# RWKV time-mix units in flight raised, with the shared SBUF slot counts rebalanced

A Trainium2 kernel in Tile, reviewed for correctness before it was run.

## The reference

~~~python
import jax, jax.numpy as jnp
from jax import lax
import numpy as np
D_MODEL = 1024
BATCH = 1
SEQ = 1024
DEPTH = 2
N_MIXERS = 4
GROUP_W = D_MODEL // N_MIXERS
HEAD_DIM = 64
N_HEADS = GROUP_W // HEAD_DIM
NORM_EPS = 1e-6
RWKV_W_RANK = 32
RWKV_A_RANK = 32
RWKV_G_RANK = 64
RWKV_GN_EPS = 64e-5
SB_BLOCK = 128
ML_CHUNK = 64
ML_CONV = 4
GATE_CAP = 15.0
DSA_BLOCK = 128
IDX_HEADS = 4
IDX_DIM = 32
TOPK_MAX = 256
ROPE_THETA = 10000.0
N_GROUPS = 4
EXP_PER_GROUP = 8
N_EXPERTS = N_GROUPS * EXP_PER_GROUP
EXPERT_FF = D_MODEL // 2
TOP_IN_GROUP = 2
MOE_BLOCK = 128
A_SIZES = (GROUP_W, GROUP_W, GROUP_W, RWKV_W_RANK, RWKV_A_RANK, RWKV_G_RANK)
B_SIZES = (GROUP_W, GROUP_W, GROUP_W)
C_SIZES = (GROUP_W, GROUP_W, GROUP_W, GROUP_W, N_HEADS, N_HEADS)
D_SIZES = (GROUP_W, HEAD_DIM, HEAD_DIM, IDX_HEADS * IDX_DIM, IDX_DIM, IDX_HEADS)
A_COLS = sum(A_SIZES)
B_COLS = sum(B_SIZES)
C_COLS = sum(C_SIZES)
D_COLS = sum(D_SIZES)
P_TOTAL = A_COLS + B_COLS + C_COLS + D_COLS
kernel_name = "hymba_style_rwkv7_stickbreak_mlstm_dsa_hmoe"
F32 = jnp.float32
def split_cols(t, sizes):
    return jnp.split(t, [int(i) for i in np.cumsum(sizes)[:-1]], axis=-1)
def rms_norm(x, g):
    xf = x.astype(F32)
    y = xf * lax.rsqrt(jnp.mean(xf * xf, -1, keepdims=True) + NORM_EPS)
    return (y * g.astype(F32)).astype(x.dtype)
def rope(x, pos):
    half = x.shape[-1] // 2
    inv = ROPE_THETA ** (-jnp.arange(half, dtype=F32) / half)
    ang = pos.astype(F32)[:, None] * inv[None, :]
    cos = jnp.cos(ang)[None, :, None, :]
    sin = jnp.sin(ang)[None, :, None, :]
    xf = x.astype(F32)
    x1, x2 = xf[..., :half], xf[..., half:]
    return jnp.concatenate([x1 * cos - x2 * sin, x2 * cos + x1 * sin], -1).astype(x.dtype)
def token_shift(p, mu):
    prev = jnp.pad(p, ((0, 0), (1, 0), (0, 0)))[:, :-1]
    return p + (prev - p) * mu
def causal_dwconv(x, w, b):
    ch = x.shape[-1]
    y = lax.conv_general_dilated(x, w[:, None, :].astype(x.dtype), window_strides=(1,),
                                 padding=((w.shape[0] - 1, 0),),
                                 dimension_numbers=('NWC', 'WIO', 'NWC'), feature_group_count=ch)
    return y + b
def rwkv7_time_mix(p, mu, w0, w2, a0, a2, g2, k_k, k_a, r_k, ln_g, ln_b):
    B, S, _ = p.shape
    H, d = N_HEADS, HEAD_DIM
    p = token_shift(p, mu)
    r, k, v, wd, ad, gd = split_cols(p, A_SIZES)
    w = -jax.nn.softplus(-(w0 + jnp.tanh(wd) @ w2)) - 0.5
    decay = jnp.exp(-jnp.exp(w.astype(F32)))
    a = jax.nn.sigmoid(a0 + ad @ a2)
    g = jax.nn.sigmoid(gd) @ g2
    kk = (k * k_k).astype(F32).reshape(B, S, H, d)
    kk = kk / jnp.maximum(jnp.sqrt(jnp.sum(kk * kk, -1, keepdims=True)), 1e-12)
    k = k * (1 + (a - 1) * k_a)
    heads = lambda t: t.astype(F32).reshape(B, S, H, d)
    r_h, k_h, v_h, w_h, a_h = heads(r), heads(k), heads(v), heads(decay), heads(a)
    def step(state, inp):
        rt, wt, kt, vt, kkt, at = inp
        sa = jnp.einsum('bhvk,bhk->bhv', state, -kkt)
        state = (state * wt[:, :, None, :] + sa[..., None] * (kkt * at)[:, :, None, :]
                 + vt[..., None] * kt[:, :, None, :])
        return state, jnp.einsum('bhvk,bhk->bhv', state, rt)
    xs = tuple(jnp.moveaxis(t, 1, 0) for t in (r_h, w_h, k_h, v_h, kk, a_h))
    _, y = lax.scan(step, jnp.zeros((B, H, d, d), F32), xs)
    y = jnp.moveaxis(y, 0, 1)
    mean = jnp.mean(y, -1, keepdims=True)
    var = jnp.mean(jnp.square(y - mean), -1, keepdims=True)
    y = (y - mean) * lax.rsqrt(var + RWKV_GN_EPS) * ln_g.astype(F32).reshape(H, d) + ln_b.astype(F32).reshape(H, d)
    bonus = jnp.sum(r_h * k_h * r_k.astype(F32).reshape(H, d), -1, keepdims=True) * v_h
    y = (y + bonus).reshape(B, S, GROUP_W) * g.astype(F32)
    return y.astype(p.dtype)
def stick_breaking_attn(q, k, v):
    B, S, H, d = q.shape
    scale = d ** -0.5
    outs = []
    for i in range(S // SB_BLOCK):
        q0 = i * SB_BLOCK
        kl = q0 + SB_BLOCK
        z = jnp.einsum('bqhd,bkhd->bhqk', q[:, q0:kl], k[:, :kl]).astype(F32) * scale
        t_idx = q0 + jnp.arange(SB_BLOCK)[:, None]
        s_idx = jnp.arange(kl)[None, :]
        mask = s_idx < t_idx
        log1m = jnp.where(mask, jax.nn.log_sigmoid(-z), 0.0)
        cs = jnp.cumsum(log1m, -1)
        log_a = jax.nn.log_sigmoid(z) + cs[..., -1:] - cs
        att = jnp.where(mask, jnp.exp(log_a), 0.0)
        outs.append(jnp.einsum('bhqk,bkhd->bqhd', att.astype(v.dtype), v[:, :kl]))
    return jnp.concatenate(outs, 1)
def mlstm_chunkwise(q, k, v, log_i, log_f):
    B, S, H, d = q.shape
    L = ML_CHUNK
    nc = S // L
    def to_chunks(t):
        t = t.reshape((B, nc, L, H) + t.shape[3:])
        return jnp.moveaxis(jnp.moveaxis(t, 3, 2), 1, 0)
    causal = jnp.tril(jnp.ones((L, L), bool))
    def chunk(carry, inp):
        c_st, n_st, m_st = carry
        qc, kc, vc, li, lf = inp
        b = jnp.cumsum(lf, -1)
        dmat = jnp.where(causal, b[..., :, None] - b[..., None, :] + li[..., None, :], -jnp.inf)
        g_inter = b + m_st[..., None]
        m_t = jnp.maximum(g_inter, jnp.max(dmat, -1))
        s_inter = jnp.exp(g_inter - m_t)
        sqk = jnp.einsum('bhtd,bhsd->bhts', qc, kc) * jnp.exp(dmat - m_t[..., None])
        num = s_inter[..., None] * jnp.einsum('bhvd,bhtd->bhtv', c_st, qc) + jnp.einsum('bhts,bhsv->bhtv', sqk, vc)
        den = s_inter * jnp.einsum('bhd,bhtd->bht', n_st, qc) + jnp.sum(sqk, -1)
        h = num / jnp.maximum(jnp.abs(den), jnp.exp(-m_t))[..., None]
        b_last = b[..., -1]
        dec = b_last[..., None] - b + li
        m_new = jnp.maximum(b_last + m_st, jnp.max(dec, -1))
        wk = jnp.exp(dec - m_new[..., None])
        s_old = jnp.exp(b_last + m_st - m_new)
        c_st = s_old[..., None, None] * c_st + jnp.einsum('bhs,bhsv,bhsd->bhvd', wk, vc, kc)
        n_st = s_old[..., None] * n_st + jnp.einsum('bhs,bhsd->bhd', wk, kc)
        return (c_st, n_st, m_new), h
    init = (jnp.zeros((B, H, d, d), F32), jnp.zeros((B, H, d), F32), jnp.zeros((B, H), F32))
    _, hs = lax.scan(chunk, init, tuple(to_chunks(t) for t in (q, k, v, log_i, log_f)))
    hs = jnp.moveaxis(jnp.moveaxis(hs, 0, 1), 2, 3)
    return hs.reshape(B, S, H, d)
def mlstm_mix(p, conv_w, conv_b, ig_b, fg_b, norm_g):
    B, S, _ = p.shape
    H, d = N_HEADS, HEAD_DIM
    qk = jax.nn.silu(causal_dwconv(p[..., :2 * GROUP_W], conv_w, conv_b))
    q, k = qk[..., :GROUP_W], qk[..., GROUP_W:]
    _, _, v, o, ig, fg = split_cols(p, C_SIZES)
    cap = lambda t: GATE_CAP * jnp.tanh(t / GATE_CAP)
    log_i = cap((ig + ig_b).astype(F32))
    log_f = jax.nn.log_sigmoid(cap((fg + fg_b).astype(F32)))
    heads = lambda t: t.astype(F32).reshape(B, S, H, d)
    h = mlstm_chunkwise(heads(q), heads(k) * d ** -0.5, heads(v), log_i, log_f)
    h = rms_norm(h, norm_g.reshape(H, d)).reshape(B, S, GROUP_W)
    return (jax.nn.sigmoid(o.astype(F32)) * h).astype(p.dtype)
def dsa_attn(q, k, v, qi, ki, wi):
    B, S, H, d = q.shape
    n_sel = min(TOPK_MAX, S // 4)
    gather = jax.vmap(lambda t, ix: t[ix])
    outs = []
    for i in range(S // DSA_BLOCK):
        q0 = i * DSA_BLOCK
        q1 = q0 + DSA_BLOCK
        kl = min(S, max(q1, n_sel))
        adm = jnp.arange(kl)[None, :] <= (q0 + jnp.arange(DSA_BLOCK))[:, None]
        sc = jnp.einsum('bqhe,bke->bqhk', qi[:, q0:q1], ki[:, :kl]).astype(F32)
        idx_score = jnp.einsum('bqh,bqhk->bqk', wi[:, q0:q1].astype(F32), jax.nn.relu(sc))
        idx_score = jnp.where(adm, idx_score, -jnp.inf)
        vals, sel = lax.top_k(idx_score, n_sel)
        valid = jnp.isfinite(vals)
        ks = gather(k[:, :kl], sel)
        vs = gather(v[:, :kl], sel)
        logits = jnp.einsum('bqhd,bqnd->bhqn', q[:, q0:q1], ks).astype(F32) * d ** -0.5
        logits = jnp.where(valid[:, None], logits, -jnp.inf)
        prob = jax.nn.softmax(logits, -1)
        outs.append(jnp.einsum('bhqn,bqnd->bqhd', prob.astype(v.dtype), vs))
    return jnp.concatenate(outs, 1)
def hier_moe(h, wg, bg, we, be, w1, w3, w2):
    B, S, D = h.shape
    N = B * S
    hf = h.reshape(N, D)
    g_prob = jax.nn.softmax((hf @ wg).astype(F32) + bg, -1)
    g_p, g_idx = lax.top_k(g_prob, 1)
    e_logits = ((hf @ we).astype(F32) + be).reshape(N, N_GROUPS, EXP_PER_GROUP)
    e_logits = jnp.take_along_axis(e_logits, g_idx[:, :, None], axis=1)[:, 0]
    e_p, e_idx = lax.top_k(jax.nn.softmax(e_logits, -1), TOP_IN_GROUP)
    gate = g_p * e_p / jnp.sum(e_p, -1, keepdims=True)
    expert = g_idx * EXP_PER_GROUP + e_idx
    n_asg = N * TOP_IN_GROUP
    flat_e = expert.reshape(n_asg)
    flat_tok = jnp.repeat(jnp.arange(N, dtype=jnp.int32), TOP_IN_GROUP)
    flat_w = gate.reshape(n_asg)
    order = jnp.argsort(flat_e)
    se = flat_e[order]
    counts = jnp.bincount(flat_e, length=N_EXPERTS)
    start = jnp.cumsum(counts) - counts
    pad_counts = (counts + MOE_BLOCK - 1) // MOE_BLOCK * MOE_BLOCK
    pad_end = jnp.cumsum(pad_counts)
    pad_start = pad_end - pad_counts
    slot = pad_start[se] + jnp.arange(n_asg) - start[se]
    n_blocks = -(-n_asg // MOE_BLOCK) + N_EXPERTS
    n_slots = n_blocks * MOE_BLOCK
    slot_tok = jnp.full((n_slots,), N, jnp.int32).at[slot].set(flat_tok[order])
    slot_w = jnp.zeros((n_slots,), F32).at[slot].set(flat_w[order])
    blk_start = jnp.arange(n_blocks) * MOE_BLOCK
    blk_e = jnp.minimum(jnp.sum(pad_end[None, :] <= blk_start[:, None], 1), N_EXPERTS - 1)
    h_pad = jnp.concatenate([hf, jnp.zeros((1, D), hf.dtype)], 0)
    def run_block(args):
        tok, e, wt = args
        xb = h_pad[tok]
        y = (jax.nn.silu(xb @ w1[e]) * (xb @ w3[e])) @ w2[e]
        return y * wt[:, None].astype(y.dtype)
    yb = lax.map(run_block, (slot_tok.reshape(n_blocks, MOE_BLOCK), blk_e,
                             slot_w.reshape(n_blocks, MOE_BLOCK)))
    out = jnp.zeros((N + 1, D), yb.dtype).at[slot_tok].add(yb.reshape(n_slots, D))[:N]
    return out.reshape(B, S, D)
def setup_inputs(seed: int = 0) -> dict:
    key = jax.random.key(seed)
    ks = iter(jax.random.split(key, 64))
    nrm = lambda shape, s: jax.random.normal(next(ks), shape, F32) * s
    L = DEPTH
    D = D_MODEL
    return {
        "x": nrm((BATCH, SEQ, D), 1.0),
        "c": nrm((BATCH, D), 1.0),
        "ada_w": nrm((L, D, 6 * D), 0.3 * D ** -0.5),
        "ada_b": nrm((L, 6 * D), 0.02),
        "norm1_g": 1.0 + nrm((L, D), 0.1),
        "norm2_g": 1.0 + nrm((L, D), 0.1),
        "w_in": nrm((L, D, P_TOTAL), D ** -0.5),
        "rk_mu": jax.random.uniform(next(ks), (L, A_COLS), F32),
        "rk_w0": nrm((L, GROUP_W), 0.5),
        "rk_w2": nrm((L, RWKV_W_RANK, GROUP_W), 0.5 * RWKV_W_RANK ** -0.5),
        "rk_a0": nrm((L, GROUP_W), 0.5),
        "rk_a2": nrm((L, RWKV_A_RANK, GROUP_W), 0.5 * RWKV_A_RANK ** -0.5),
        "rk_g2": nrm((L, RWKV_G_RANK, GROUP_W), RWKV_G_RANK ** -0.5),
        "rk_kk": 0.85 + nrm((L, GROUP_W), 0.1),
        "rk_ka": 1.0 + nrm((L, GROUP_W), 0.1),
        "rk_rk": nrm((L, GROUP_W), 0.1),
        "rk_ln_g": 1.0 + nrm((L, GROUP_W), 0.1),
        "rk_ln_b": nrm((L, GROUP_W), 0.02),
        "sb_norm_g": 1.0 + nrm((L, GROUP_W), 0.1),
        "ml_conv_w": nrm((L, ML_CONV, 2 * GROUP_W), ML_CONV ** -0.5),
        "ml_conv_b": nrm((L, 2 * GROUP_W), 0.02),
        "ml_ig_b": -1.0 + nrm((L, N_HEADS), 0.5),
        "ml_fg_b": 3.0 + nrm((L, N_HEADS), 0.5),
        "ml_norm_g": 1.0 + nrm((L, GROUP_W), 0.1),
        "ds_qn_g": 1.0 + nrm((L, HEAD_DIM), 0.1),
        "ds_kn_g": 1.0 + nrm((L, HEAD_DIM), 0.1),
        "ds_out_g": 1.0 + nrm((L, GROUP_W), 0.1),
        "w_out": nrm((L, N_MIXERS * GROUP_W, D), (N_MIXERS * GROUP_W) ** -0.5),
        "moe_wg": nrm((L, D, N_GROUPS), D ** -0.5),
        "moe_bg": nrm((L, N_GROUPS), 0.01),
        "moe_we": nrm((L, D, N_EXPERTS), D ** -0.5),
        "moe_be": nrm((L, N_EXPERTS), 0.01),
        "moe_w1": nrm((L, N_EXPERTS, D, EXPERT_FF), D ** -0.5),
        "moe_w3": nrm((L, N_EXPERTS, D, EXPERT_FF), D ** -0.5),
        "moe_w2": nrm((L, N_EXPERTS, EXPERT_FF, D), EXPERT_FF ** -0.5),
    }
def reference(x, c, ada_w, ada_b, norm1_g, norm2_g, w_in, rk_mu, rk_w0, rk_w2, rk_a0, rk_a2, rk_g2,
              rk_kk, rk_ka, rk_rk, rk_ln_g, rk_ln_b, sb_norm_g, ml_conv_w, ml_conv_b, ml_ig_b, ml_fg_b,
              ml_norm_g, ds_qn_g, ds_kn_g, ds_out_g, w_out, moe_wg, moe_bg, moe_we, moe_be,
              moe_w1, moe_w3, moe_w2):
    B, S, _ = x.shape
    H, d = N_HEADS, HEAD_DIM
    pos = jnp.arange(S)
    c_act = jax.nn.silu(c)
    for l in range(DEPTH):
        mod = (c_act @ ada_w[l] + ada_b[l])[:, None, :]
        sh1, sc1, gt1, sh2, sc2, gt2 = jnp.split(mod, 6, axis=-1)
        h = rms_norm(x, norm1_g[l]) * (1 + sc1) + sh1
        p = h @ w_in[l]
        pA, pB, pC, pD = split_cols(p, (A_COLS, B_COLS, C_COLS, D_COLS))
        yA = rwkv7_time_mix(pA, rk_mu[l], rk_w0[l], rk_w2[l], rk_a0[l], rk_a2[l], rk_g2[l],
                            rk_kk[l], rk_ka[l], rk_rk[l], rk_ln_g[l], rk_ln_b[l])
        qb, kb, vb = (t.reshape(B, S, H, d) for t in split_cols(pB, B_SIZES))
        yB = rms_norm(stick_breaking_attn(qb, kb, vb), sb_norm_g[l].reshape(H, d)).reshape(B, S, GROUP_W)
        yC = mlstm_mix(pC, ml_conv_w[l], ml_conv_b[l], ml_ig_b[l], ml_fg_b[l], ml_norm_g[l])
        qd, kd, vd, qi, ki, wi = split_cols(pD, D_SIZES)
        qd = rope(rms_norm(qd.reshape(B, S, H, d), ds_qn_g[l]), pos)
        kd = rope(rms_norm(kd[:, :, None, :], ds_kn_g[l]), pos)[:, :, 0]
        qi = rope(qi.reshape(B, S, IDX_HEADS, IDX_DIM), pos)
        ki = rope(ki[:, :, None, :], pos)[:, :, 0]
        wi = wi * (IDX_HEADS ** -0.5 * IDX_DIM ** -0.5)
        yD = rms_norm(dsa_attn(qd, kd, vd, qi, ki, wi), ds_out_g[l].reshape(H, d)).reshape(B, S, GROUP_W)
        y = jnp.concatenate([yA, yB, yC, yD], -1) @ w_out[l]
        x = x + gt1 * y
        h = rms_norm(x, norm2_g[l]) * (1 + sc2) + sh2
        x = x + gt2 * hier_moe(h, moe_wg[l], moe_bg[l], moe_we[l], moe_be[l], moe_w1[l], moe_w3[l], moe_w2[l])
    return x
_drawn_inputs = setup_inputs
def setup_inputs(seed=0):
    import zlib
    import numpy as np
    out = dict(_drawn_inputs(seed))
    spreads = {}
    factors = {'rk_w0': 4.035,
     'rk_w2': 8.0,
     'rk_a0': 2.879,
     'rk_a2': 3.43,
     'rk_kk': 8.0,
     'rk_ka': 5.775,
     'rk_rk': 2.893,
     'rk_ln_g': 6.322,
     'rk_ln_b': 8.0,
     'sb_norm_g': 4.169,
     'ml_conv_b': 8.0,
     'ml_ig_b': 8.0,
     'ml_norm_g': 6.484,
     'ds_qn_g': 6.852,
     'ds_kn_g': 7.119,
     'ds_out_g': 3.748,
     'moe_bg': 8.0,
     'moe_be': 8.0}
    for name, (base, spread) in spreads.items():
        noise = np.random.default_rng([zlib.crc32(name.encode()), seed]).standard_normal(out[name].shape)
        drawn = base * np.exp(spread * noise) if base else spread * noise
        out[name] = __import__('jax').numpy.asarray(drawn.astype(out[name].dtype))
    for name, factor in factors.items():
        out[name] = (out[name] * factor).astype(out[name].dtype)
    return out
~~~

## The kernel before

This version passed the check below.

Parts that the change does not touch are left out, as marked.

~~~python
import math
from contextlib import ExitStack
import numpy as np
import concourse.bass as bass
import concourse.tile as tile
from concourse import mybir
from concourse._compat import with_exitstack
F32 = mybir.dt.float32
F32R = mybir.dt.float32r
BF16 = mybir.dt.bfloat16
I32 = mybir.dt.int32
U32 = mybir.dt.uint32
U16 = mybir.dt.uint16
AF = mybir.ActivationFunctionType
ALU = mybir.AluOpType
AX = mybir.AxisListType
PSUM = bass.MemoryType.PSUM
DRAM = bass.MemoryType.DRAM
P = 128
S = 1024
D = 1024
NT = 8
L_LAYERS = 2
SLOT = 1056
NEG = -1.0e30
A0, B0, C0, D0 = 0, 896, 1664, 2696
PTOT = 3244
TABLE = {AF.Exp: 6, AF.Ln: 6, AF.Sigmoid: 2, AF.Tanh: 2, AF.Silu: 18}
PSB = {"pj": 3, "a": 2, "b": 3}
PARAM_ROWS = [("mu", 7), ("w0", 2), ("a0", 2), ("kk", 2), ("ka", 2), ("rk", 2), ("lng", 2), ("lnb", 2),
              ("sbg", 2), ("cw", 16), ("cb", 4), ("mlg", 2), ("dsg", 2), ("n1", 8), ("n2", 8)]
PARAM_OFF = {}
# ... lines 33 to 36 left out
NPARAM = _o
CONST_COLS = {}
# ... lines 39 to 71 left out
CONSTS = const_table()
NCONST = CONST_COLS["lev"][0]
class K:
    def __init__(self, ctx, tc, nbig, nmed, consts_dram):
        self.tc, self.nc, self.n = tc, tc.nc, 0
        self.ctx = ctx
        self.bigp = ctx.enter_context(tc.tile_pool(name="big", bufs=nbig))
        self.medp = ctx.enter_context(tc.tile_pool(name="med", bufs=nmed))
        self.cp = ctx.enter_context(tc.tile_pool(name="cp", bufs=1))
        self.sp = ctx.enter_context(tc.tile_pool(name="sp", bufs=2))
        self.ps = ctx.enter_context(tc.tile_pool(name="ps", bufs=1, space=PSUM))
        self.cst = self.cp.tile([P, NCONST], F32, name="cst")
# ... lines 84 to 86 left out
        self.lev = self.cp.tile([P, 384], BF16, name="levb")
# ... lines 88 to 93 left out
    def big(self, name, cols=SLOT, dt=F32):
        t = self.bigp.tile([P, cols], dt, tag="big", name=self.uid(name))
        return t
    def small(self, name, cols, bufs=2, dt=F32, parts=P):
        if cols > 160:
            return self.medp.tile([parts, cols], dt, tag="med", name=self.uid(name))
        return self.sp.tile([parts, cols], dt, tag=f"s_{name}", name=self.uid(name), bufs=bufs)
    def med(self, name, cols=512, dt=F32):
        return self.small(name, cols, dt=dt)
    def psum(self, tag, cols=512):
        return self.ps.tile([P, cols], F32, tag=tag, name=self.uid(tag), bufs=PSB[tag])
# ... lines 105 to 132 left out
    def rsqrt(self, out, x):
        V = self.nc.vector
# ... lines 135 to 141 left out
    def order(self, later, earlier, how=mybir.DependencyClass.NoSync):
        self.tc.add_manual_dep(later, earlier.name, mybir.DependencyInfo(how, mybir.DependencyReason.DATA),
# ... lines 144 to 151 left out
WAIT = -1.0
# ... lines 153 to 185 left out
HALF = 512
class Rwkv:
# ... lines 188 to 218 left out
    def prep(self, ct, hf):
        k, nc, pc = self.k, self.k.nc, self.pc
        V, G = nc.vector, nc.gpsimd
# ... lines 222 to 285 left out
    def unit(self, ct, hf, nb, own):
        k, nc, j = self.k, self.k.nc, self.job[ct, hf]
        V, G = nc.vector, nc.gpsimd
# ... lines 289 to 302 left out
        for h in range(2):
            hs = ch[h]
            pm = k.psum("pj", 256).rearrange("p (x t) -> p x t", x=4)
            for x, src in ((0, be), (2, ka)):
                for c in ch:
                    k.mm(pm[c, x:x + 2], src[hs, 128 * nb + c.start:128 * nb + c.stop], ar[hs, :, c])
            V.tensor_tensor(mp[:, h], pm, mk, op=ALU.mult)
        yield
        two = lambda x: x.rearrange("p (h t) -> p h t", h=2)
        ml, w1 = [two(w[:, 128 * i:128 * i + 128]) for i in range(2)], two(ra[:, 256:384])
        tt = w[:, 256:512].rearrange("p (x h t) -> p x h t", x=2, h=2)
        l2, one = mp[:, :, 0, :], k.c("rep64").unsqueeze(1).to_broadcast([P, 2, 64])
        lv = lambda i: k.lev[:, 64 * i:64 * i + 64].unsqueeze(1).to_broadcast([P, 2, 64])
        V.tensor_tensor(tt[:, 1], l2, lv(0), op=ALU.mult)
        V.tensor_tensor(tt[:, 1], tt[:, 1], one, op=ALU.add)
        for i in range(2):
            G.tensor_tensor(ml[i], l2, lv(i + 1), op=ALU.mult)
        def chunks(*jobs):
            for h in range(2):
                for out, a, b in jobs:
                    for c in ch:
                        k.mm(out[c, h], a[c, h], b[c, h])
        pT = two(k.psum("b", 128))
        for h in range(2):
            for c in ch:
                k.mm(pT[c, h], tt[c, 1, h], k.c("rep64")[c])
        k.act(tt[:, 0], pT)
        yield
        for i in range(5):
            last = i == 4
            pw = two(k.psum("b", 128))
            chunks((pw, ml[i % 2], tt[:, 0]))
            k.act(w1, pw)
            if i < 3:
                G.tensor_tensor(ml[i % 2], l2, lv(i + 3), op=ALU.mult)
            pT = k.psum("pj", 256).rearrange("p (x h t) -> p x h t", x=2, h=2)
            chunks(*[(pT[:, 0], tt[:, 1], w1)] * (not last), (pT[:, 1], w1, tt[:, 1]))
            if last:
                V.tensor_tensor(tt[:, 1], pT[:, 1], tt[:, 1], op=ALU.add)
            else:
                V.tensor_tensor(tt, pT, tt, op=ALU.add)
            yield
        pn = two(k.psum("b", 128))
        chunks((pn, mp[:, :, 2, :], two(bkv[:, 2, :])))
        V.tensor_copy(rh[:, :, 1, :], pn)
        pu = two(k.psum("b", 256))
        chunks((pu, tt[:, 1], two(ra[:, 0:256])))
        k.act(au.rearrange("p h x c -> p h (x c)"), pu)
        yield
        rp = k.small("rp", 128, bufs=3)
        pys = [k.psum("pj", 128) for _ in ch]
        for x, (a, b, st, sp) in enumerate(((au[:, :, 0, :], 1, True, True), (au[:, :, 1, :], 1, True, False),
                                            (two(bkv[:, 2, :]), 3, False, True))):
            for c, py in zip(ch, pys):
                for h in range(2):
                    o = 64 * min(x, 1)
                    k.mm(py[ch[h], o:o + 64], a[c, h], mp[c, h, b, :], start=st, stop=sp)
        for c, py in zip(ch, pys):
            V.tensor_tensor(rp[:, c], py[:, 0:64], ar[:, 1, c], op=ALU.add)
            k.act(y[:, 128 * nb + c.start:128 * nb + c.stop], py[:, 64:128])
        gt, hs_ = k.small("gt", 128, bufs=3), k.small("hf", 128, bufs=3)
        for c, js in enumerate(ch):
            pg = k.psum("b", 128)
            for h in range(2):
                hs = ch[h]
                k.mm(pg[hs, 0:64], au[js, h, 0, :], bkv[js, 0, hs])
                k.mm(pg[hs, 64:128], bkv[js, 0, hs], au[js, h, 1, :], stop=False)
                k.mm(pg[hs, 64:128], bkv[js, 1, hs], bkv[js, 2, hs], start=False)
            V.tensor_tensor(gt[:, js], pg[:, 0:64], k.c("rep64"), op=ALU.add)
            k.act(hs_[:, js], pg[:, 64:128], scale=j["F"][:, 2 * nb + c:2 * nb + c + 1])
        yield
        s = self.s.get(ct)
        if nb == 0 and hf:
            s1 = k.small("st", 64, bufs=4)
            V.tensor_scalar(s1, s, j["e0"], None, op0=ALU.mult)
            s = s1
        py = k.psum("b", 128)
        for c in range(2):
            js = slice(64 * c, 64 * c + 64)
            if s is not None:
                for h in range(2):
                    hs = slice(64 * h, 64 * h + 64)
                    k.mm(py[hs, js], s[hs], rp[hs, js])
            if hf and nb == 3 and c:
                break
            s1 = k.small("st", 64, bufs=4)
            if s is None:
                V.tensor_copy(s1, hs_[:, js])
            else:
                p = k.psum("b", 64)
                for h in range(2):
                    hs = slice(64 * h, 64 * h + 64)
                    k.mm(p[hs], gt[hs, js], s[hs])
                V.scalar_tensor_tensor(s1, p, j["F"][:, 2 * nb + c:2 * nb + c + 1], hs_[:, js],
                                       op0=ALU.mult, op1=ALU.add)
            s = s1
        self.s[ct] = s
        lo = 64 if nb == 0 and hf == 0 else 0
        V.tensor_tensor(y[:, 128 * nb + lo:128 * nb + 128], y[:, 128 * nb + lo:128 * nb + 128], py[:, lo:128], op=ALU.add)
        yield
    def out(self, ct, hf, part):
        k, pc, j = self.k, self.pc, self.job[ct, hf]
        t = slice(256 * part, 256 * part + 256)
        y, V = self.y[ct, hf][:, t], k.nc.vector
        pm = k.psum("b", 256)
        k.mm(pm, k.c("blk64"), y)
        V.scalar_tensor_tensor(y, pm, -1.0 / 64, y, op0=ALU.mult, op1=ALU.add)
        sq = k.med("sqh", 256)
        k.act(sq, y, AF.Square, scale=0.125)
        pv = k.psum("b", 256)
        k.mm(pv, k.c("blk64"), sq)
        k.act(sq, pv, AF.Ln, bias=self.eps)
        k.act(sq, sq, AF.Exp, scale=-0.5)
        V.scalar_tensor_tensor(sq, y, pc("lng", ct), sq, op0=ALU.mult, op1=ALU.mult)
        V.scalar_tensor_tensor(sq, sq, pc("lnb", ct), j["bon"][:, t], op0=ALU.add, op1=ALU.add)
        pg = k.psum("b", 256)
        k.mm(pg, self.lw[64:128, 128 * ct:128 * ct + 128], j["gd"][64:128, t])
        V.tensor_tensor(y, sq, pg, op=ALU.mult)
        self.done.add((ct, hf, part))
        yield
    def run(self, width=3):
        self.job = {}
        jobs = [(ct, hf) for hf in range(2) for ct in range(2)]
        yield from self.prep(*jobs[0])
        units = [(ct, 0, nb) for ct in range(2) for nb in range(4)] + [(ct, 1, nb) for nb in range(4) for ct in range(2)]
        ahead = {(0, 0, 1): jobs[1], (1, 0, 0): jobs[2], (1, 0, 2): jobs[3]}
        live, side = [], []
        k = self.k
        free = [(k.med("ra"), k.med("bkv", 384), k.med("mp"), k.med("tl")) for _ in range(width)]
        while units or live or side:
            while units and len(live) < width and units[0][:2] in self.job and "bon" in self.job[units[0][:2]]:
                u = units.pop(0)
                own = free.pop(0)
                live.append((u, self.unit(*u, own), own))
                if u in ahead:
                    side.append(self.prep(*ahead[u]))
            for it in list(live):
                try:
                    next(it[1])
                    yield
                except StopIteration:
                    live.remove(it)
                    free.append(it[2])
                    if it[0][2] % 2:
                        side.append(self.out(*it[0][:2], it[0][2] // 2))
            for g in list(side):
                try:
                    next(g)
                    yield
                except StopIteration:
                    side.remove(g)
def head_norm(k, y, g, extra=None, eps=None):
    V = k.nc.vector
    sq = k.med("sqh")
    k.act(sq, y, AF.Square, scale=0.125)
    pv = k.psum("b")
    k.mm(pv, k.c("blk64"), sq, stop=extra is None)
    if extra is not None:
        k.mm(pv, extra[0], extra[1], start=False)
    k.act(sq, pv, AF.Ln, bias=eps)
    k.act(sq, sq, AF.Exp, scale=-0.5)
    V.scalar_tensor_tensor(y, y, g, sq, op0=ALU.mult, op1=ALU.mult)
def values(k, i, ats, v):
    py = k.psum("b", 128)
    for b in range(i + 1):
        for h, at in enumerate(ats):
            hs = slice(64 * h, 64 * h + 64)
            k.mm(py[hs], v(b, hs), at[:, 128 * b:128 * b + 128], start=b == 0, stop=b == i)
    return py
class Stick:
    def __init__(self, k, pc):
        self.k, self.pc = k, pc
        self.qk, self.y, self.done = {}, {}, set()
    def unit(self, i, h, ats, own):
        k, nc = self.k, self.k.nc
        V, G = nc.vector, nc.gpsimd
        q, kt = self.qk[i // 4, h // 2]
        q = q[:, 512 * (h % 2) + 128 * (i % 4):512 * (h % 2) + 128 * (i % 4) + 128]
        kl = 128 * (i + 1)
        z, e = own
        for o in range(0, kl, 512):
            n = min(512, kl - o)
            pz = k.psum("a", n)
            k.mm(pz, q, kt[h % 2][0][:, o:o + n], stop=False)
            k.mm(pz, q, kt[h % 2][1][:, o:o + n], start=False)
            V.tensor_scalar(z[:, o:o + n], pz, 40.0, None, op0=ALU.min)
        k.act(e[:, :kl], z[:, :kl], AF.Exp)
        k.act(e[:, :kl], e[:, :kl], AF.Ln, bias=1.0)
        yield
        dg = slice(kl - 128, kl)
        G.tensor_tensor(e[:, dg], e[:, dg], k.c("sl"), op=ALU.mult)
        V.tensor_tensor_scan(e[:, :kl][:, ::-1], e[:, :kl][:, ::-1], e[:, :kl][:, ::-1], initial=0.0,
                             op0=ALU.add, op1=ALU.bypass)
        V.tensor_tensor(z[:, :kl], z[:, :kl], e[:, :kl], op=ALU.subtract)
        k.act(z[:, :kl], z[:, :kl], AF.Exp)
        G.tensor_tensor(z[:, dg], z[:, dg], k.c("sl"), op=ALU.mult)
        yield
        at = e
        for o in range(0, kl, 512):
            n = min(512, kl - o)
            pt = k.psum("a", n)
            for b in range(n // 128):
                k.tr(pt[:, 128 * b:128 * b + 128], z[:, o + 128 * b:o + 128 * b + 128])
            k.ev(at[:, o:o + n], pt)
        ats.append(at)
        yield
    def run(self, tk, l):
        k = self.k
        groups = [(f, ct) for f in range(2) for ct in range(2)]
        own = [(k.big("z"), k.big("e")) for _ in range(3)]
        self.load(tk, l, *groups[0])
        for g, (f, ct) in enumerate(groups):
            if g > 1:
                self.load(tk, l, f, ct)
            n = 4 * f + 4
            self.v = k.big("sv", 128 * n).rearrange("p (n c) -> p n c", n=n)
            k.nc.sync.dma_start(self.v, tk.pk[l][0:128 * n, 128 * ct:128 * ct + 128].rearrange("(n p) c -> p n c", p=P))
            y = k.med("yb")
            self.y[ct, f] = y
            for i in range(4 * f, 4 * f + 4):
                if i == 2 and g == 0:
                    self.load(tk, l, *groups[1])
                ats = []
                gens = [self.unit(i, 2 * ct + h, ats, own[(2 * i + h) % 3]) for h in range(2)]
                while gens:
                    for n in list(gens):
                        try:
                            next(n)
                            yield
                        except StopIteration:
                            gens.remove(n)
                py = values(k, i, ats, lambda b, hs: self.v[:, b, hs])
                yield
                k.ev(y[:, 128 * (i % 4):128 * (i % 4) + 128], py)
            head_norm(k, y, self.pc("sbg", ct), eps=self.eps)
            self.done.add((ct, f))
            yield
    def load(self, tk, l, f, ct):
        k = self.k
        rows = lambda j, h, x: tk.rows(l, "b", 4 * x + j)[64 * h:64 * h + 64]
        dma = lambda t, src: k.nc.sync.dma_start(t.bitcast(F32), src)
# ... lines 544 to 558 left out
class Mlstm:
# ... lines 560 to 565 left out
    def take_t(self, j, h, ps):
        k, nc = self.k, self.k.nc
        V, G = nc.vector, nc.gpsimd
# ... lines 569 to 587 left out
    def gates(self):
        k, nc = self.k, self.k.nc
        V = nc.vector
# ... lines 591 to 644 left out
    def chunk(self, c):
        k, nc = self.k, self.k.nc
        V = nc.vector
# ... lines 648 to 701 left out
    def finish(self, f):
        k, nc = self.k, self.k.nc
        V = nc.vector
# ... lines 705 to 738 left out
    def tanh(self):
        self.k.act(self.gt, self.gt, AF.Tanh, scale=1.0 / 15)
    def run(self):
        k = self.k
        yield from self.gates()
# ... lines 744 to 750 left out
TOPK = 256
class Dsa:
# ... lines 753 to 782 left out
    def i_later(self, i, ps):
        k = self.k
        V = k.nc.vector
# ... lines 786 to 831 left out
    def score(self, i):
        k, nc = self.k, self.k.nc
        V = nc.vector
# ... lines 835 to 856 left out
    def search(self):
        k, nc = self.k, self.k.nc
        V = nc.vector
# ... lines 860 to 865 left out
        place = {2: (0, 0), 4: (0, 384), 7: (0, 1024), 3: (1, 0), 5: (1, 512), 6: (2, 0)}
        width = lambda i: 128 * (i + 1)
        key = {i: kb[a][:, o:o + width(i)] for i, (a, o) in place.items()}
        junk = [kb[1][:, 1280:2048], kb[2][:, 896:1920]]
        eqb = k.big("eq", 2 * SLOT, BF16)
        ajunk = eqb[:, 0:1024]
        half = {i: self.sc[i][:, :width(i)].bitcast(BF16).rearrange("p (n x) -> p n x", x=2) for i in tiles}
        for j, i in enumerate(tiles):
            V.memset(num[:, j:j + 1], float(width(i)))
        def counts(keys, val, g):
            for j in range(3 * g, 3 * g + 3):
                i, v = tiles[j], val[:, j:j + 1]
                if i in on_act:
                    k.act(ajunk[:, :width(i)], keys[i], AF.Sign, scale=-1.0, bias=v, accum_out=cnt[:, j:j + 1])
                else:
                    V.tensor_scalar(junk[j % 3 - 1][:, :width(i)], keys[i], v, None, op0=ALU.is_lt, op1=ALU.add,
                                    accum_out=cnt[:, j:j + 1])
                yield
# ... lines 884 to 891 left out
        for j, i in enumerate(tiles):
            V.tensor_scalar(junk[1][:, :width(i)], half[i][:, :, 1], 0.0, None, op0=ALU.is_ge, op1=ALU.add,
                            accum_out=cnt[:, j:j + 1])
        V.tensor_scalar(sg, cnt, float(TOPK), 2.0, op0=ALU.is_ge, op1=ALU.mult)
        V.tensor_scalar(sg, sg, -1.0, None, op0=ALU.add)
        for j, i in enumerate(tiles):
            k.act(key[i], half[i][:, :, 1], scale=sg[:, j:j + 1])
            n = width(i)
            if i in on_act:
                V.tensor_scalar(lim[:, j:j + 1], sg[:, j:j + 1], float(n - 2 * TOPK + 1), None, op0=ALU.mult)
# ... lines 902 to 950 left out
        for j, i in enumerate(tiles):
            n = width(i)
            s = self.sc[i][:, :n]
            V.tensor_scalar(key[i], s, thr[:, j:j + 1], None, op0=ALU.is_gt, op1=ALU.add, accum_out=cnt[:, j:j + 1])
# ... lines 955 to 962 left out
    def unit(self, i, h, ats):
        k, nc = self.k, self.k.nc
        V = nc.vector
# ... lines 966 to 992 left out
    def load(self, f, ct):
        k = self.k
        self.q[f, ct] = k.big("dq", 1024, F32R)
        for h in range(2):
            k.nc.sync.dma_start(self.q[f, ct][:, 512 * h:512 * h + 512].bitcast(F32),
                                self.rows(2 * ct + h)[:, 512 * f:512 * f + 512])
    def run(self):
        k = self.k
        self.y, self.q = {}, {}
# ... lines 1002 to 1033 left out
NE = 32
class Moe:
# ... lines 1036 to 1046 left out
    def first(self, eq, n, key, mn, io):
        V = self.k.nc.vector
# ... lines 1049 to 1052 left out
    def route(self):
        k, nc = self.k, self.k.nc
        V = nc.vector
# ... lines 1056 to 1060 left out
        G, E = self.lg[:, :, 0:4], self.lg[:, :, 4:36].rearrange("p n (g e) -> p n g e", g=4)
# ... lines 1062 to 1099 left out
        A = [prod[:, 256 * (c + 1):256 * (c + 2)].rearrange("p (n g e) -> p n g e", n=NT, g=4) for c in range(2)]
# ... lines 1101 to 1103 left out
        A = [a.rearrange("p n g e -> p n (g e)") for a in A]
# ... lines 1105 to 1118 left out
        T = k.big("rs", 768, F32R).rearrange("p (n x e) -> p n x e", n=NT, x=3), k.big("rs", 768, F32R).rearrange("p (n x e) -> p n x e", n=NT, x=3)
# ... lines 1120 to 1213 left out
    def overflow(self, gt2):
        k, nc, tc = self.k, self.k.nc, self.k.tc
        V = nc.vector
# ... lines 1217 to 1275 left out
        if before:
            k.order(getattr(i, "ins", i), self.last_w)
            if bind:
                self.after = getattr(i, "ins", i), None
        i = V.tensor_tensor(h, h, pg, op=ALU.mult)
        if before and bind:
            self.after = self.after[0], getattr(i, "ins", i)
        return h
    def t_mid(self, h):
        k = self.k
        pt = k.psum("b", 512)
        for j in range(4):
            k.tr(pt[:, 128 * j:128 * j + 128], h[:, 128 * j:128 * j + 128])
        hh, hl = k.small("hh", 512, dt=F32R), k.small("hl", 512, dt=F32R)
        self.split(hh, hl, pt)
        return hh, hl
    def down(self, h, next_w, si, gate, gt2, before=None):
        k, V = self.k, self.k.nc.vector
        hh, hl = h
        py = [k.psum(t, 512) for t in ("b", "b")]
        for q in range(4):
            js = slice(128 * q, 128 * q + 128)
            for n, (wh, wl) in enumerate(next_w()):
                k.mm(py[n], hh[:, js], wh, start=q == 0, stop=False)
                k.mm(py[n], hl[:, js], wh, start=False, stop=False)
                k.mm(py[n], hh[:, js], wl, start=False, stop=q == 3)
        late = before() if before else None
        yo = k.big("yo", 1024)
        for n in range(2):
            ns = slice(512 * n, 512 * n + 512)
            i = V.scalar_tensor_tensor(yo[:, ns], py[n], gate, gt2[:, ns], op0=ALU.mult, op1=ALU.mult)
            if late:
                k.order(getattr(i, "ins", i), late)
        k.nc.gpsimd.indirect_dma_start(out=self.xs, out_offset=bass.IndirectOffsetOnAxis(ap=si.bitcast(U32), axis=0),
                                       in_=yo, in_offset=None, compute_op=ALU.add)
    def stream(self, keys, load, ahead):
        k, nc = self.k, self.k.nc
        raws = []
        def fetch(behind=None):
            if keys:
                e, w, q = keys.pop(0)
                raw = k.big("wr", 1024)
                dst = raw.rearrange("p (a f) -> p a f", a=2) if w < 2 else raw
                i = nc.sync.dma_start(dst, load(e, w, q))
                if behind is not None:
                    k.order(getattr(i, "ins", i), behind, mybir.DependencyClass.Sync)
                raws.append((w, raw))
        def more(n, behind=None):
            for i in range(n):
                fetch(behind if i == 0 else None)
        more(ahead)
        def next_w():
            fetch()
            w, raw = raws.pop(0)
            wh, wl = k.big("wh", 1024, F32R), k.big("wl", 1024, F32R)
            i = k.act(wh, raw)
            self.last_w = getattr(i, "ins", i)
            if self.after and self.after[0]:
                k.order(getattr(i, "ins", i), self.after[0])
            i = nc.vector.tensor_tensor(wl, raw, wh.bitcast(F32), op=ALU.subtract)
            if self.after:
                k.order(getattr(i, "ins", i), self.after[1])
            self.last_s = getattr(i, "ins", i)
            return [(wh[:, a:a + 512], wl[:, a:a + 512]) for a in (0, 512)]
        return next_w, more
    def split(self, hi, lo, src):
        k = self.k
        a = k.act(hi, src)
        d = k.nc.vector.tensor_tensor(lo, src, hi.bitcast(F32), op=ALU.subtract)
        self.last = [getattr(i, "ins", i) for i in (a, d)]
    after, more, gathered = None, None, []
    def prefetch(self, n):
        l = self.l
        if self.more:
            return self.more(n)
        w1, w3, w2 = (self.ins[n][l] for n in ("moe_w1", "moe_w3", "moe_w2"))
        def load(e, w, q):
            if w < 2:
                return (w1, w3)[w][e, 256 * q:256 * q + 256, :].rearrange("(a p) f -> p a f", p=P)
            return w2[e, 128 * q:128 * q + 128, :]
        up = lambda e: [(e, w, q) for q in range(4) for w in range(2)]
        down = lambda e: [(e, 2, q) for q in range(4)]
        keys = up(0)
        for e in range(1, NE):
            keys += up(e) + down(e - 1)
        keys += down(NE - 1)
        self.next_w, self.more = self.stream(keys, load, n)
    def experts(self, ne, xg, si, gate, gt2):
        next_w = self.next_w
        x, h, early = {0: self.t_in(xg(0))}, {}, []
        yield
        take = lambda: early.pop(0) if early else next_w()
        def ahead(n):
            early.extend(next_w() for _ in range(n))
            return self.last_s
        for e in range(ne + 1):
            if e + 2 < ne:
                xg(e + 2)
            if e < ne:
                up_h = self.up(x.pop(e), take, (lambda: ahead(1)) if 0 < e else None, False)
            if e + 1 < ne:
                x[e + 1] = self.t_in(xg(e + 1), self.last_s if e else None)
            if e:
                self.down(h.pop(e - 1), take, si(e - 1), gate(e - 1), gt2, (lambda: ahead(2)) if e < ne - 1 else None)
            if e < ne:
                h[e] = self.t_mid(up_h)
            yield
    def run(self, gt2):
        sp, xgs = self.spill(), {}
        col = lambda t: lambda e: t[:, e:e + 1]
        def xg(e):
            if e in xgs:
                return xgs.pop(e)
            xgs[e] = self.gather(self.gi[:, e:e + 1])
        for e in range(2):
            xg(e)
        for e, _ in enumerate(self.experts(NE, xg, col(self.si), col(self.gate), gt2)):
            if e > 3:
                next(sp, None)
            yield
NBIG, NMED = 23, 38
AHEAD = 6.0
PRE1, PRE2 = 5, 4
NAMES = ["x", "c", "ada_w", "ada_b", "norm1_g", "norm2_g", "w_in", "rk_mu", "rk_w0", "rk_w2", "rk_a0", "rk_a2", "rk_g2",
         "rk_kk", "rk_ka", "rk_rk", "rk_ln_g", "rk_ln_b", "sb_norm_g", "ml_conv_w", "ml_conv_b", "ml_ig_b", "ml_fg_b",
         "ml_norm_g", "ds_qn_g", "ds_kn_g", "ds_out_g", "w_out", "moe_wg", "moe_bg", "moe_we", "moe_be", "moe_w1",
         "moe_w3", "moe_w2"]
PARAM_IN = {"mu": "rk_mu", "w0": "rk_w0", "a0": "rk_a0", "kk": "rk_kk", "ka": "rk_ka", "rk": "rk_rk", "lng": "rk_ln_g",
            "lnb": "rk_ln_b", "sbg": "sb_norm_g", "cw": "ml_conv_w", "cb": "ml_conv_b", "mlg": "ml_norm_g",
            "dsg": "ds_out_g", "n1": "norm1_g", "n2": "norm2_g"}
PT = {"a": 0, "gd": 768, "sg": 896, "aa": 1152, "b": 1408, "c": 2432, "d": 2944}
PT_ROWS = 3456
class Trunk:
    def __init__(self, ctx, tc, ins, out):
        self.tc, self.nc, self.ins, self.out = tc, tc.nc, ins, out
        self.k = K(ctx, tc, NBIG, NMED, ins["consts"])
        self.dp = ctx.enter_context(tc.tile_pool(name="dp", bufs=1, space=DRAM))
        dt = lambda n, s: self.dp.tile(s, F32, name=n)
        self.modd = [dt(f"modd{l}", [6 * D]) for l in range(2)]
        self.xs = [dt("xs0", [S + P, D]), out[0]]
        self.h2d = [dt(f"h2d{l}", [S, D]) for l in range(2)]
        self.pt = [dt(f"pt{l}", [PT_ROWS, S]) for l in range(2)]
        self.pk = [dt(f"pk{l}", [S, 768]) for l in range(2)]
        self.setup()
    def setup(self):
        k, nc, ins = self.k, self.nc, self.ins
        V, G, cp = nc.vector, nc.gpsimd, k.cp
        cr = k.big("crow", 128)
        G.memset(cr, 0.0)
        nc.scalar.dma_start(cr[0:8], ins["c"].rearrange("o (n p) -> (o n) p", p=P))
        self.raw = k.big("prow", 128)
        G.memset(self.raw, 0.0)
        for l in range(L_LAYERS):
            for n, cnt in PARAM_ROWS:
                src = ins[PARAM_IN[n]][l]
                src = src.rearrange("t (n p) -> (t n) p", p=P) if n == "cw" else src.rearrange("(n p) -> n p", p=P)
                o = 64 * l + PARAM_OFF[n]
                nc.gpsimd.dma_start(self.raw[o:o + cnt], src)
        pt = k.psum("b", 128)
        k.tr(pt, cr)
        cs = k.small("cs", 16, bufs=1)
        k.act(cs[:, 0:8], pt[:, 0:8], AF.Sigmoid)
        V.tensor_tensor(cs[:, 8:16], cs[:, 0:8], pt[:, 0:8], op=ALU.mult)
        self.cz = cp.tile([P, 8, 32], F32, name="cz")
        G.memset(self.cz, 0.0)
        V.tensor_copy(self.cz[:, :, 0], cs[:, 8:16])
        self.eps = k.eps = cp.tile([P, 2], F32, name="eps")
        G.memset(self.eps[:, 0:1], 1e-6)
        G.memset(self.eps[:, 1:2], 64e-5)
        self.rst = cp.tile([P, S], BF16, name="rst")
        G.memset(self.rst, 1.0)
        self.one = cp.tile([P, P], F32, name="one")
        G.memset(self.one, 1.0)
        G.memset(self.rst.rearrange("p (c l) -> p c l", l=64)[:, :, 0], 0.0)
        self.sums = cp.tile([P, 2, P], BF16, name="sums")
        V.tensor_copy(self.sums[:, 0], k.c("su"))
        G.memset(self.sums[:, 1], 1.0)
        self.idb = cp.tile([P, P], BF16, name="idb")
        V.tensor_copy(self.idb, k.c("ident"))
        self.mneg4 = cp.tile([P, 4, P], BF16, name="mneg4")
        V.tensor_copy(self.mneg4, k.c("mneg").unsqueeze(1).to_broadcast([P, 4, P]))
        self.zd = cp.tile([P, 256], F32, name="zd")
        G.memset(self.zd[:, 0:128], 0.0)
        V.tensor_copy(self.zd[:, 128:256], k.c("dneg"))
    def params(self):
        k, nc, ins = self.k, self.nc, self.ins
        V, G, cp = nc.vector, nc.gpsimd, k.cp
        pt = k.psum("b", 128)
        k.tr(pt, self.raw)
        self.prm = cp.tile([P, 128], F32, name="prm")
        V.tensor_copy(self.prm, pt)
        self.drv = cp.tile([P, 2, 10], F32, name="drv")
        for l in range(2):
            o = 64 * l
            V.tensor_scalar(self.drv[:, l, 0:7], self.prm[:, o:o + 7], -1.0, 1.0, op0=ALU.mult, op1=ALU.add)
            o += PARAM_OFF["ka"]
            V.tensor_scalar(self.drv[:, l, 7:9], self.prm[:, o:o + 2], -1.0, 1.0, op0=ALU.mult, op1=ALU.add)
        z = k.big("zero", 1024)
        G.memset(z, 0.0)
        for l in range(2):
            nc.gpsimd.dma_start(self.xs[l][S:S + P, :], z)
    def small_weights(self, l):
        nc, ins = self.nc, self.ins
        tile_of = lambda n, c: self.k.cp.tile([P, c], F32, tag=n, name=f"{n}{l}")
        self.lw = tile_of("lw", 256)
        for a, b, n in ((0, 32, "rk_w2"), (32, 64, "rk_a2"), (64, 128, "rk_g2")):
            nc.scalar.dma_start(self.lw[a:b], ins[n][l])
        g = tile_of("gain", 320)
        nc.scalar.dma_start(g[:, 0:64], ins["ds_qn_g"][l].partition_broadcast(P))
        nc.scalar.dma_start(g[:, 256:320], ins["ds_kn_g"][l].partition_broadcast(P))
        for h in range(1, 4):
            nc.gpsimd.tensor_scalar(g[:, 64 * h:64 * h + 64], g[:, 0:64], 1.0, None, op0=ALU.mult)
        self.gain = g.rearrange("p (h c) -> p h c", h=5)
        self.gb = tile_of("gb", 8)
        nc.scalar.dma_start(self.gb[:, 0:4], ins["ml_ig_b"][l].partition_broadcast(P))
        nc.scalar.dma_start(self.gb[:, 4:8], ins["ml_fg_b"][l].partition_broadcast(P))
        self.wr = tile_of("wr", 288).rearrange("p (k e) -> p k e", k=8)
        nc.scalar.dma_start(self.wr[:, :, 0:4], ins["moe_wg"][l].rearrange("(k p) e -> p k e", p=P))
        nc.scalar.dma_start(self.wr[:, :, 4:36], ins["moe_we"][l].rearrange("(k p) e -> p k e", p=P))
        self.rb = tile_of("rb", 36)
        nc.scalar.dma_start(self.rb[:, 0:4], ins["moe_bg"][l].partition_broadcast(P))
        nc.scalar.dma_start(self.rb[:, 4:36], ins["moe_be"][l].partition_broadcast(P))
    def pc(self, l):
        def get(n, j):
            if n == "omu":
                return self.drv[:, l, j:j + 1]
            if n == "oka":
                return self.drv[:, l, 7 + j:8 + j]
            o = 64 * l + PARAM_OFF[n] + j
            return self.prm[:, o:o + 1]
        return get
    def ada(self, l, gs):
        k, nc = self.k, self.nc
        V = nc.vector
        for g in gs:
            ab, c0 = k.med("ab"), 2048 * g
            nc.gpsimd.memset(ab, 0.0)
            nc.sync.dma_start(ab[0:P:32, :], self.ins["ada_b"][l, c0:c0 + 2048].rearrange("(a f) -> a f", a=4))
            p = k.psum("pj", 512)
            for kk in range(8):
                w = []
# ... lines 1517 to 1700 left out
    def layer(self, l):
# ... lines 1702 to 1742 left out
        def rest():
            yield from until(lambda: "proj" in stage)
            ys[6], ys[7] = (both(ds.y, c) for c in range(2))
            ml.load(self, l)
            yield from ml.run()
            ys[4], ys[5] = (both(ml.y, c) for c in range(2))
            yield from sb.run(self, l)
        def dsr():
            yield from until(lambda: "proj" in stage)
            yield from ds.run()
        def outs():
            yield from until(lambda: 7 in ys and gt1)
# ... lines 1755 to 1804 left out
        weave(k, [(proj(), 257)], [(select(), 100)])
        weave(k, [(rw.run(), 260)], [(dsr(), 350), (rest(), 140)], [(mods(), 550)], [(outs(), 150)])
        drain([moe.route()])
        gt2 = self.mod(l, 5)
        drain([moe.run(gt2)])
        if l + 1 < L_LAYERS:
            self.head(l + 1)
# ... lines 1812 to 1885 left out
    def tokens_x(self, l, i):
        x = self.k.big("x", 1024)
        self.k.nc.sync.dma_start(x, self.xs[l][128 * i:128 * i + 128, :])
        return x
    def run(self):
        drain([self.ada(0, [0])])
        self.head(0)
# ... lines 1893 to 1898 left out
def trunk_kernel(ctx, tc, ins, out):
    Trunk(ctx, tc, ins, out).run()
def kernel(**inputs):
    import concourse.bacc as bacc
# ... lines 1903 to 1907 left out
    for n, a in host.items():
        arrays[f"in_{n}_dram"] = a
        ins[n] = nc.dram_tensor(f"in_{n}_dram", a.shape, mybir.dt.from_np(a.dtype), kind="ExternalInput").ap()
    out = nc.dram_tensor("out_0_dram", (1, S + P, D), F32, kind="ExternalOutput").ap()
# ... lines 1912 to 1916 left out
~~~

## The change

The change runs four RWKV chunk units side by side instead of three, so that one unit's chain of small matmuls and PSUM evacuations hides behind the others. Each extra unit needs its own `ra`, `bkv`, `mp` and `tl` buffers, so the medium pool grows by four slots. The large pool gives up two slots to pay for them, which keeps the SBUF footprint about the same. The arithmetic is untouched.

~~~diff
--- before.py
+++ after.py
@@ -419,9 +419,9 @@
         k.mm(pg, self.lw[64:128, 128 * ct:128 * ct + 128], j["gd"][64:128, t])
         V.tensor_tensor(y, sq, pg, op=ALU.mult)
         self.done.add((ct, hf, part))
         yield
-    def run(self, width=3):
+    def run(self, width=4):
         self.job = {}
         jobs = [(ct, hf) for hf in range(2) for ct in range(2)]
         yield from self.prep(*jobs[0])
         units = [(ct, 0, nb) for ct in range(2) for nb in range(4)] + [(ct, 1, nb) for nb in range(4) for ct in range(2)]
@@ -1392,9 +1392,9 @@
         for e, _ in enumerate(self.experts(NE, xg, col(self.si), col(self.gate), gt2)):
             if e > 3:
                 next(sp, None)
             yield
-NBIG, NMED = 23, 38
+NBIG, NMED = 21, 42
 AHEAD = 6.0
 PRE1, PRE2 = 5, 4
 NAMES = ["x", "c", "ada_w", "ada_b", "norm1_g", "norm2_g", "w_in", "rk_mu", "rk_w0", "rk_w2", "rk_a0", "rk_a2", "rk_g2",
          "rk_kk", "rk_ka", "rk_rk", "rk_ln_g", "rk_ln_b", "sb_norm_g", "ml_conv_w", "ml_conv_b", "ml_ig_b", "ml_fg_b",
~~~

## The check

The check is the build for the chip, then a run in the instruction-level simulator with its race detector on. The run must end, and the outputs must be finite and agree with the reference within bounds. The ways it can end:

A. it passes
B. a data race: two accesses to the same memory (SBUF, PSUM or DRAM) that nothing orders, a PSUM bank conflict among them
C. a semaphore race: a wait that different increments can meet, or an increment or clear that is not ordered with a wait and can change what the wait sees
D. deadlock or hang: instructions wait on each other for ever, whether the build finds the cycle, the simulator stops, or the run times out
E. NaN or inf turns up in an output or on the way
F. wrong values: finite, but they differ from the reference by more than the check allows
G. a read of memory that was never written or still holds another tile's data, or an access out of bounds
H. the build refuses the kernel: no space, an operand or instruction that the hardware rules do not allow, or a check of the builder such as low-precision accumulation
I. the chip stops the program with an error

## The review, before the run

**SBUF space.** A big slot is 1056 × 4 = 4224 bytes and a med slot is 528 × 4 = 2112 bytes. The old sum is 23·4224 + 38·2112 = 177408 and the new one is 21·4224 + 42·2112 = 177408. The build has the same room per partition. Safe.

**Med slots.** `free` takes four med tiles per unit of width, and `NMED` grows by four. At width 4, `(1,0,0)` and `(1,0,2)` start in the same round, so `prep(0,1)` and `prep(1,1)` now run together. That raises the med peak a little. The hidden part of `prep` keeps this from being closed fully.

**Big slots.** `Stick.run` holds six plus loads, the DSA search holds several, and the expert stream prefetches more. Two fewer slots is a risk that the excerpt cannot close.

**PSUM.** `PSB` is 3 + 2 + 3 = 8, the full bank count in the Trainium skill's PSUM page. There is no spare bank for a fourth unit.

**State order.** Units of one `ct` start in `nb` order and have equal stage counts, so `self.s[ct]` is read and written in order. Tile orders the conflicting accesses that it sees, so races, stale reads and wrong values are unlikely.

**Per-unit small tiles: the least trusted place.** `rp`, `gt` and `hf` are allocated with `bufs=3`, one per unit at the old width. They are not part of `own` and did not grow. `run` steps every live unit once per round, so at width 4 the code order is: this stage for U0, U1, U2, U3, and only then U0's state stage, which reads them. U3's `gt` and `hf` therefore need U0's slots back.

U3's two `pg` tiles take two of the three "b" slots. Their matmuls need only `au` and `bkv`, so they are written. Their evacuations, `V.tensor_tensor(gt[:, js], pg[:, 0:64], ...)` and `k.act(hs_[:, js], ...)`, then wait for U0's `gt` and `hf`. Tiles of one tag are first written in code order, so U0's `py` and `p`, also "b" tiles, come after both `pg` tiles.

*First half, U0 = (ct,0,0).* `s` is None at c = 0, so `s1` is a plain copy of `hs_`. At c = 1 the `py` matmuls need only that copy and `rp`. The final add into `y` can run early and free `py`, and `p` then takes its slot. This narrowly gets through, provided other streams need only one "b" slot at a time in between.

*Second half.* Both preps have stepped together, so `(0,1,0)`, `(1,1,0)`, `(0,1,1)`, `(1,1,1)` start in one round. U0 = (0,1,0) has a real state. The "b" slots are then:
- slot 1: U3 `pg`, c = 0, waiting for U0's `gt` and `hf`
- slot 2: U3 `pg`, c = 1, waiting for the same
- slot 3: U0 `py`, whose c = 1 half needs `s1` from `p` of c = 0
- wanted: U0 `p`, c = 0, with no slot left

U0's `gt` is released only after `k.mm(p[hs], gt[hs, js], s[hs])` for both chunks, and that needs `p`. `py` cannot finish without the same `p`. The cycle is closed. Freeing U1's or U2's `gt` does not help, because their `py` and `p` come later still in the "b" order.

At width 3 the third unit has its own `gt`, `hf` and `rp` slots, so its `pg` tiles always drain. That explains why the earlier version passes.

**Other holds.** U3's `pys` also keep two of three "pj" slots while waiting for `rp`. This adds pressure but is not needed for the cycle. The `st` tag with four slots is a serial chain and drains.

The slot scheduler should find no progress while building. A big-slot shortage would show up the same way.

Chances: A 0.08, B 0.01, C 0.01, D 0.85, E 0.005, F 0.015, G 0.01, H 0.015, I 0.005.

Forecast: D

## The result

The version deadlocked.

~~~text
DeadlockException: Deadlock detected!
Tile code5850_28491 (needed by I-28492, InstTensorCopy from kernel.py::1129) is waiting for a slot of tag 's_code' of pool 'sp' (bufs=1); all of that tag's slots are held by code2080_11248.
Tile sdm5872_28554 (needed by I-28555, InstTensorScalarPtr from kernel.py::1156) is waiting for a slot of tag 's_sdm' of pool 'sp' (bufs=2); all of that tag's slots are held by sdm2102_11311, sdm2495_12718.
Tile lw1_17902 (needed by I-17903, InstDMACopy from kernel.py::1482) is waiting for a slot of tag 'lw' of pool 'cp' (bufs=1); all of that tag's slots are held by lw0_291.
Tile wr1_17915 (needed by I-17916, InstDMACopy from kernel.py::1493) is waiting for a slot of tag 'wr' of pool 'cp' (bufs=1); all of that tag's slots are held by wr0_304.
Tile rb1_17918 (needed by I-17919, InstDMACopy from kernel.py::1496) is waiting for a slot of tag 'rb' of pool 'cp' (bufs=1); all of that tag's slots are held by rb0_307.
Tile gt1677_9073 (needed by I-9082, InstTensorTensor from kernel.py::371) is waiting for a slot of tag 's_gt' of pool 'sp' (bufs=3); all of that tag's slots are held by gt1631_8860, gt1657_8957, gt1666_9016.
Tile rp1674_9054 (needed by I-9069, InstTensorTensor from kernel.py::361) is waiting for a slot of tag 's_rp' of pool 'sp' (bufs=3); all of that tag's slots are held by rp1628_8841, rp1654_8938, rp1663_8997.
Tile b1687_9121 (needed by I-9122, InstMatmult from kernel.py::113) is waiting for a slot of tag 'b' of pool 'ps' (bufs=3); all of that tag's slots are held by b1679_9075, b1680_9084, b1685_9117.
Tile pj1730_9296 (needed by I-9297, InstMatmult from kernel.py::117) is waiting for a slot of tag 'pj' of pool 'ps' (bufs=3); all of that tag's slots are held by pj1675_9055, pj1676_9056, pj1721_9248.
If the tiles on a line above must be live at the same time, raise bufs= for their tag or give some of them another tag.
  line 1912, in kernel: with tile.TileContext(nc, schedule_with_timeline_sim=True) as tc:
~~~

## Why

**The fault.** `def run(self, width=4)` puts four units in flight. Three of the SBUF tiles each unit makes for itself stayed at three slots: `rp = k.small("rp", 128, bufs=3)` and `gt, hs_ = k.small("gt", 128, bufs=3), k.small("hf", 128, bufs=3)`. `run` steps every live unit once per round, so in code order a fourth unit makes its `gt` and `hf` before the first unit's state stage has read its own.

**Placing the tiles.** One stage names its tiles in the order `rp`, two "pj", `gt`, `hf`, two `pg`. From rp1674 that gives pj1675, pj1676, gt1677, hf1678, b1679, b1680. The message prints all but hf1678. The other three sets start at rp1628, rp1654 and rp1663, with gt1631, gt1657 and gt1666 three names later each. These four units come in that code order.

The instruction numbers agree. After b1679_9075 come six matmuls, 9076 to 9081. I-9082 is then `V.tensor_tensor(gt[:, js], pg[:, 0:64], ...)`, the instruction that waits for a `gt` slot.

The next "b" tile in code order that is still held is b1685_9117. Two matmuls into it would be 9118 and 9119, an `st` tile 9120, then b1687_9121 with its matmul I-9122. That is the state stage of a unit with an incoming state: `py`, the c = 0 pair of `py` matmuls, `s1`, and `p` for c = 0. A unit with `s` None makes no c = 0 `py` matmul and takes a second `st` before `p`, so it does not fit.

**The cycle.**
- b1679 and b1680 are the fourth unit's `pg` tiles. They are freed only when their sums reach gt1677 and its `hf`. gt1677 waits for one of gt1631, gt1657, gt1666, all earlier in code.
- A `gt` is freed after `k.mm(p[hs], gt[hs, js], s[hs])`. Tiles of one tag are first written in code order, and no "b" tile older than b1679 is still held. So none of the three holders has its `p` tiles behind it: the next one due is b1687.
- b1687 waits for a "b" slot, held by b1679, b1680 and b1685.
- b1685 is `py`. Its c = 1 half reads the `s1` that comes out of b1687, so it cannot be freed first.

All three "b" slots are shut. At width 3 each live unit has its own `gt`, `hf` and `rp`, so one live unit's `pg` tiles do not wait for another live unit's `gt` or `hf`.

**Lines beside the cause.** rp1674 waits for the same stalled units and keeps pj1675 and pj1676, which is part of why pj1730 cannot start. The state stage needs no "pj" tile, so this is a consequence. The lines for `lw`, `wr`, `rb`, `code` and `sdm` concern tiles created far later. `NBIG, NMED = 21, 42` is not in the cycle: no "big" or "med" tag is listed. No `s_hf` line appears either, probably because I-9082 and the ACT read of the same `pg` bank are ordered.

**Repair (not run).** `bufs=4` for both `gt` and `hf` lets the fourth unit's `pg` tiles drain, which removes the cycle. One of the two is not enough, since `pg` needs both. `bufs=4` for `rp` as well would free the "pj" slots. Each extra slot is 512 bytes of data per partition. Going back to `width=3` removes the fault along with the purpose of the change.

**Not settled.** Which `(ct, hf, nb)` the four units are; whether the added slots fit in SBUF; whether 21 big slots suffice once this cycle is gone.

## On a chip

The build stops, so no program reaches a chip. Under the order in which Tile hands out the slots of a tag, the wait is a true cycle rather than a checker's caution: the Trainium skill's page on debugging hangs lists an unsatisfiable set of dependencies as a cause of kernel hangs, so a program carrying these waits would never end.

## The review in hindsight

The review was right in letter and mechanism. The deciding step was to list the tiles a unit makes outside `own` and set their `bufs=3` against the new width. It then filled the three "b" slots by name: `pg`, `pg`, `py`, with `p` wanted. The tool's line for b1687, with b1679, b1680 and b1685 as holders, is that table.

It also separated the case where `s` is None, which by its reasoning narrowly gets through, from the case with a real state. The instruction numbers around b1685 and b1687 fit only the latter. Its remark that `pys` hold two "pj" slots without being needed for the cycle matches pj1675 and pj1676.

One step stays unconfirmed: "Both preps have stepped together, so `(0,1,0)`, `(1,1,0)`, `(0,1,1)`, `(1,1,1)` start in one round." The message does not name the units, and most of `prep` is left out of the excerpt. The argument only needs four units in step, the first with an incoming state.

## What to carry to other kernels

When the number of items in flight is raised, find every tile an item allocates for itself and compare its `bufs` with the new count, not only the buffers passed in. Then ask what a blocked item holds while it waits: here a missing SBUF slot pinned PSUM slots that the releasing item needed. Count the scarce tag in code order, for the first item and for one with a carried-in state, since the two can differ by one slot.
